# A change to a kernel

A Trainium2 kernel in raw Bass. Each change is traced through the code before it is run; then its result is given, and at the end why.

## The inputs

From the reference program:

~~~python
D_MODEL = 1024
BATCH = 1
SEQ = 256
DEPTH = 1
MEM_LEN = 256
EPS = 1e-6
S5_WIDTH = 512
S5_GROUP = 16
S5_GROUPS = S5_WIDTH // S5_GROUP
S5_STATE = 64
SGU_WIDTH = 1024
SGU_HEADS = 8
SGU_HEAD_DIM = SGU_WIDTH // SGU_HEADS
CHUNK = 128
XATTN_HEADS = 4
XATTN_HEAD_DIM = D_MODEL // XATTN_HEADS
D_FF = ((8 * D_MODEL // 3 + 255) // 256) * 256
OFF_U = S5_WIDTH
OFF_V = OFF_U + SGU_WIDTH
OFF_GA = OFF_V + SGU_WIDTH
OFF_GB = OFF_GA + D_MODEL
IN_COLS = OFF_GB + D_MODEL
DEPTH_2 = 2
GRID_W = 64
CTX_LEN = 256
HEAD_DIM = 64
BRANCH_WIDTH = D_MODEL // 2
FOURIER_GROUP_DIM = 64
FOURIER_GROUPS = BRANCH_WIDTH // FOURIER_GROUP_DIM
CONV_WIDTH = BRANCH_WIDTH
CONV_KERNEL = 31
GQA_Q_HEADS = BRANCH_WIDTH // HEAD_DIM
GQA_GROUP = 4
GQA_KV_HEADS = GQA_Q_HEADS // GQA_GROUP
DIFF_QK_DIM = HEAD_DIM
DIFF_V_DIM = 2 * HEAD_DIM
DIFF_HEADS = BRANCH_WIDTH // DIFF_V_DIM
N_BRANCH = 4
FFN_HIDDEN = -(-8 * D_MODEL // (3 * 256)) * 256
ROPE_BASE = 10000.0
Q_BLOCK = 128
LN_EPS = 1e-5
def setup_inputs(seed=0):
    out = dict(first_inputs(seed))
    for name, value in second_inputs(seed + 1).items():
        if name != "x":
            out[name + "_2"] = value
    return out
def setup_inputs(seed=0):
    import zlib
    import numpy as np
    out = dict(_drawn_inputs(seed))
    spreads = {}
    factors = {'mix_norm_g': 4.762,
     's5_lam_re': 8.0,
     's5_lam_im': 3.506,
     's5_log_step': 3.547,
     's5_b_re': 4.925,
     's5_b_im': 4.935,
     's5_c_re': 4.946,
     's5_c_im': 4.872,
     'sgu_ln_g': 8.0,
     'sgu_ln_b': 8.0,
     'sgu_bias': 7.574,
     'xattn_norm_g': 8.0,
     'mem_norm_g': 8.0,
     'ffn_norm_g': 3.892,
     'norm_mix_2': 8.0,
     'conv_b_2': 8.0,
     'conv_ln_g_2': 8.0,
     'conv_ln_b_2': 8.0,
     'q_norm_2': 8.0,
     'k_norm_2': 8.0,
     'lam_q1_2': 4.222,
     'lam_k1_2': 3.076,
     'lam_q2_2': 3.802,
     'lam_k2_2': 5.47,
     'diff_norm_2': 8.0,
     'norm_ffn_2': 6.851,
     'final_norm_2': 2.904}
    for name, (base, spread) in spreads.items():
        noise = np.random.default_rng([zlib.crc32(name.encode()), seed]).standard_normal(out[name].shape)
        drawn = base * np.exp(spread * noise) if base else spread * noise
        out[name] = __import__('jax').numpy.asarray(drawn.astype(out[name].dtype))
    for name, factor in factors.items():
        out[name] = (out[name] * factor).astype(out[name].dtype)
    return out
~~~

## The kernel

This version passes the check below. Parts that the changes do not touch are left out, as marked.

~~~python
from contextlib import ExitStack
import concourse.bass as bass
from concourse import mybir
import numpy as np
F32 = mybir.dt.float32
F32R = mybir.dt.float32r
ALU = mybir.AluOpType
ACT = mybir.ActivationFunctionType
AX = mybir.AxisListType
P = 128
T = 256
D = 1024
# ... lines 13 to 45 left out
def schedule():
    s = [("glu", 1), ("gate_a", 4), ("proj_a", 2), ("gate_b", 4), ("proj_b", 4),
         ("out", 4), ("mem_q", 4), ("mem_o", 4), ("ffn_up", 22), ("ffn_down", 11)]
    for p in ("c0", "x0", "c1", "x1"):
        if p == "c1":
            s += [(p + k, n) for k, n in (("kv", 1), ("dk", 2), ("dv", 2))]
        else:
            s += [(p + k, n) for k, n in (
                ("conv_u", 2), ("conv_g", 2), ("four", 2), ("q", 2), ("kv", 1), ("dq", 2), ("dk", 2), ("dv", 2),
                ("gate0", 4), ("proj0", 2), ("gate1", 4), ("proj1", 2), ("gate3", 4), ("proj3", 2),
# ... lines 56 to 58 left out
BANKS = {"proj0": ((0, 1), (2, 3)), "gate1": ((0,), (1,), (2,), (0,)), "proj1": ((1, 2), (0, 1)),
# ... lines 60 to 95 left out
DENSE_AT = {x: i for i, x in enumerate([x for x in EARLY if x[0] != "ada"])}
# ... lines 97 to 114 left out
def build(nc, t, out, consts):
    ctx = ExitStack()
    with ctx:
# ... lines 118 to 147 left out
        dft64 = sb("dft64", [P, 2 * P])
# ... lines 149 to 157 left out
        ones = sb("ones", [P, P])
# ... lines 159 to 257 left out
        L = ctx.enter_context(nc.psum_tensor("L", [P, 4, 512], F32))
        M = ctx.enter_context(nc.psum_tensor("M", [P, 4, 512], F32))
# ... lines 260 to 278 left out
        flats_set, dve_step, act_step, pool_step = sem("flats_set"), sem("dve_step"), sem("act_step"), sem("pool_step")
        turned, turned_out = sem("turned"), sem("turned_out")
# ... lines 281 to 300 left out
        qk_sq, qk_sum, qk_ms, qk_root, qk_n, qk_rot, d_rot, kd_dup, kd_dupc = [
            sem(x) for x in ("qk_sq", "qk_sum", "qk_ms", "qk_root", "qk_n", "qk_rot", "d_rot",
# ... lines 303 to 344 left out
        FFN_NORM = {"": 3, "c0": 6, "x0": 8, "x1": 11}
        BEFORE_NORM = {2: "out", 3: "mem_o", 5: "ffn_down", 6: "c0out", 8: "x0out", 10: "x0ffn_down", 11: "x1out",
                       12: "x1ffn_down"}
        NEXT_NORM = {"": 4, "c0": 7, "x0": 9}
        FULL_OF = {"c0": 0, "x0": 1, "x1": 2}
        ROPE_OF = {"x0": 0, "x1": 1}
# ... lines 351 to 463 left out
        def _(sp):
# ... lines 465 to 499 left out
            for name, dst in (("dft64", dft64), ("swap", swap), ("pair_ones", pair_ones)):
# ... lines 501 to 587 left out
        def _(pool):
# ... lines 589 to 593 left out
            nc.gpsimd.memset(ones[:, :], 1.0).then_inc(flats_set, 1)
# ... lines 595 to 652 left out
        def _(pe):
            mm = nc.tensor.matmul
# ... lines 655 to 662 left out
            def product(dst, wh, wr, xh, xr, first, last, skip=False, weights_move=False):
                ops = ((wh, xh), (wh, xr), (wr, xh)) if not weights_move else ((wh, xh), (wr, xh), (wh, xr))
                for i, (w, x) in enumerate(ops):
                    a, b = (x, w) if weights_move else (w, x)
                    ins = mm(dst, a, b, start=first and i == 0, stop=last and i == 2, skip_group_check=skip)
# ... lines 668 to 691 left out
                banks = BANKS[name[2:]][k]
                if q == 0:
                    if name[2:6] == "proj" and k == 0:
                        pe.wait_ge(branch_ready, 2 + 4 * FULL_OF[name[:2]] + BRANCHES.index(name[-1]) + 1)
                    begin(u, UNIT_USES[name, k])
                if name[2:6] == "proj":
                    wh, wr = parts(u, HC)
                    for c in range(HC):
                        ins = product(L[:, banks[q // 2], q % 2 * T:(q % 2 + 1) * T], wh[:, c, q * P:(q + 1) * P],
                                      wr[:, c, q * P:(q + 1) * P], b_high[:, c, :], b_rest[:, c, :], c == 0, c == HC - 1)
                else:
                    wh, wr = parts(u, DC)
                    o, c0 = q // 2, q % 2 * 4
                    for c in range(c0, c0 + 4):
                        ins = product(L[:, banks[0], o * T:(o + 1) * T], wh[:, c, o * P:(o + 1) * P], wr[:, c, o * P:(o + 1) * P],
                                      n_high[:, c, :], n_rest[:, c, :], c == 0, c == DC - 1)
                if q == 3:
                    ins.then_inc(unit_done, 1)
            def whole_units(name, k0, before={}):
                for k in range(k0, COUNT[name]):
                    if k in before:
                        before[k]()
                    for q in range(4):
                        quarter_unit(name, k, q)
            def cols_linear(name, before={}, chunk=None, start=0):
                def one(u, j, k):
                    if isinstance(j, int) and j in before:
                        before[j]()
                    if chunk is not None and u.first == FIRST[name]:
                        first_unit(u, k, name, chunk)
                    else:
                        cols_unit(u, k, name, n_high, n_rest)
                each_unit(pe, name, one, start)
            def rows_linear(name, before={}):
                def one(u, j, k):
                    if j in before:
                        before[j]()
                    begin(u, [(k % 4, uses(name, k, u.turn))])
                    wh, wr = parts(u, DC)
                    for a in range(2):
                        for c in range(DC):
                            ins = product(L[:, k % 4, a * T:(a + 1) * T], wh[:, c, :], wr[:, c, :],
                                          n_high[:, c, a * P:(a + 1) * P], n_rest[:, c, a * P:(a + 1) * P],
                                          c == 0, c == DC - 1, weights_move=True)
                    ins.then_inc(unit_done, 1)
                each_unit(pe, name, one)
            def acc_unit(u, xh, xr, at, first, last):
                wh, wr = parts(u, 2)
                for c in range(2):
                    for o in range(DC):
                        ins = product(L[:, o // 2, o % 2 * T:(o % 2 + 1) * T], wh[:, c, o * P:(o + 1) * P],
                                      wr[:, c, o * P:(o + 1) * P], xh[:, at + c, :] if isinstance(at, int) else xh[:, bass.ds(at + c, 1), :].rearrange("p a t -> p (a t)"),
                                      xr[:, at + c, :] if isinstance(at, int) else xr[:, bass.ds(at + c, 1), :].rearrange("p a t -> p (a t)"),
                                      first and c == 0 and o % 2 == 0, last and c == 1, skip=True)
                ins.then_inc(unit_done, 1)
            def acc_linear(name, xh, xr, before={}):
                first, n = FIRST[name], COUNT[name]
                if 0 in before:
                    before[0]()
                begin(Unit(first), [(b, BANK_USES[name][b]) for b in range(4)])
                acc_unit(Unit(first), xh, xr, 0, True, n == 1)
                turns = (n - 2) // 4
                if turns > 1:
                    with pe.Fori(0, turns) as i:
                        for k in range(1, 5):
                            u = Unit(first + k, i)
                            begin(u, [])
                            acc_unit(u, xh, xr, 8 * i + 2 * k, False, False)
                else:
                    turns = 0
                for k in range(1 + 4 * turns, n):
                    if k in before:
                        before[k]()
                    begin(Unit(first + k), [])
                    acc_unit(Unit(first + k), xh, xr, 2 * k, False, k == n - 1)
            def turn_tokens(rows_ap, done):
                for b in range(4):
                    for c in range(2):
                        for a in range(2):
                            ins = nc.tensor.transpose(M[:, b, c * T + a * P:c * T + (a + 1) * P],
# ... lines 772 to 780 stand in the diff
                    ins = mm(M[:, 0, 0:T], ones[:, :], m[:, c, :], start=c == 0, stop=c == DC - 1)
                ins.then_inc(sum_ready, 1)
                keep_busy(spare)
            def attention(key, before, parts_of, values_of, beside={}, clear={}, between=None):
                tasks = TASKS[key]
                nk = keys_of(key)[1]
                exps, (th, tr) = store_of(key)
                def score(x):
                    if x["g"] >= 2:
                        pe.wait_ge(expd, x["g"] - 1)
                    pe.wait_ge(op_rest, max(NEED[key, "k", x["h"]], NEED[key, "q", x["h"]]))
                    pairs = parts_of(x["h"], x["map"], x["qt"])
                    (kh, kr), (qh, qr) = (split_of(key, what, x["h"]) for what in "kq")
                    for i, (q, kk) in enumerate(pairs):
                        ins = product(score_bank[x["g"] % 2][:, 0:nk], qh[q], qr[q], kh[kk], kr[kk], i == 0, i == len(pairs) - 1)
                    ins.then_inc(scores, 1)
                def score_maps(x, y):
                    if x["g"] >= 2:
                        pe.wait_ge(expd, x["g"])
                    pe.wait_ge(op_rest, max(NEED[key, "k", x["h"]], NEED[key, "q", x["h"]]))
                    (kh, kr), (qh, qr) = (split_of(key, what, x["h"]) for what in "kq")
                    for i, (qq, kk) in enumerate(((qh, kh), (qr, kh), (qh, kr))):
                        for z in (x, y):
                            (q, k), = parts_of(z["h"], z["map"], z["qt"])
                            ins = mm(score_bank[z["g"] % 2][:, 0:nk], qq[q], kk[k], start=i == 0, stop=i == 2)
                            if i == 2:
                                ins.then_inc(scores, 1)
                def turn(i, x):
                    pe.wait_ge(probs, x["group"] + 1)
                    if x["group"] >= 2:
                        pe.wait_ge(probs_T_rest, x["group"] - 1)
                    if i < 4:
                        pe.wait_ge(bank_free[3], after(before, 3))
                    for c in range(nk // P):
                        ins = nc.tensor.transpose(turned_bank[x["group"] % 2][:, c * P:(c + 1) * P],
                                                  exps[(i - x["map"]) % 3][:, c * P:(c + 1) * P], ident[:, :])
                    ins.then_inc(probs_T, 1)
                def values(x):
                    pe.wait_ge(probs_T_rest, x["group"] + 1)
                    pe.wait_ge(op_rest, NEED[key, "v", x["h"]])
                    if x["head"]:
                        pe.wait_ge(o_ready, x["head"])
                    if x["h"] in clear:
                        clear[x["h"]]()
                    vh, vr = split_of(key, "v", x["h"])
                    for dst, sl in values_of(x["h"], head_bank):
                        for c in range(nk // P):
                            ins = product(dst, vh[:, c, sl], vr[:, c, sl], th[:, c, :], tr[:, c, :], c == 0, c == nk // P - 1)
                    ins.then_inc(attended, 1)
                for name, k, q in quarters_at(key, -1):
                    quarter_unit(name, k, q)
                maps = kind_of(key) == "diff"
                if maps:
                    score_maps(tasks[0], tasks[1])
                else:
                    score(tasks[0])
                    score(tasks[1])
                for i, x in enumerate(tasks):
                    if i + 2 < len(tasks) and not maps:
                        score(tasks[i + 2])
                    for name, k, q in quarters_at(key, i):
                        quarter_unit(name, k, q)
                    if i + 2 < len(tasks) and maps and i % 2:
                        score_maps(tasks[i + 1], tasks[i + 2])
                    if between is not None:
                        between(i)
                    if x["whole"]:
                        turn(i, x)
                    if (key, i - 1) in END_OF:
                        values(tasks[i - 1])
                    if i in beside:
                        beside[i]()
                values(tasks[-1])
            def token_sums(k, bank):
                for c in range(DC):
                    pe.wait_ge(sq_ready, 4 * k + c // 2 + 1)
                    ins = mm(L[:, bank, 0:T], ones[:, :], m[:, c, :], start=c == 0, stop=c == DC - 1)
                ins.then_inc(sum_ready, 1)
            def early_begin(x):
                i, d = EARLY_AT[x], DENSE_AT[x]
# ... lines 861 to 864 left out
            def early_cols(x, acts, chunk=None):
                w, bank = early_begin(x)
                if chunk is None:
                    for o in range(2):
                        for c in range(DC):
                            ins = mm(bank[:, o * T:(o + 1) * T], w[:, c, o * P:(o + 1) * P], acts[:, c, :], start=c == 0, stop=c == DC - 1)
                else:
                    for c in range(DC):
                        chunk(c)
                        for o in range(2):
                            ins = mm(bank[:, o * T:(o + 1) * T], w[:, c, o * P:(o + 1) * P], acts[:, c, :],
                                     start=c == 0 and o == 0, stop=c == DC - 1, skip_group_check=True)
                ins.then_inc(early_done, 1)
            def early_rows(x, acts):
                w, bank = early_begin(x)
                for a in range(2):
                    for c in range(DC):
                        ins = mm(bank[:, a * T:(a + 1) * T], acts[:, c, a * P:(a + 1) * P], w[:, c, :], start=c == 0, stop=c == DC - 1)
                ins.then_inc(early_done, 1)
            def modulation(a):
# ... lines 885 to 891 left out
                for q in range(4):
                    ins = mm(L[32 * q:32 * q + 2, 2, :], silu_c[:, kc, :], raw[:, early_slot(i), q * 512:(q + 1) * 512],
                             start=kc == 0, stop=kc == 7, skip_group_check=True)
                ins.then_inc(early_done, 1)
            def late_modulation(kc, slot, dst, done):
                for q in range(4):
                    ins = mm(dst[32 * q:32 * q + 2, :], silu_c[:, kc, :], slot[:, q * 512:(q + 1) * 512],
# ... lines 899 to 918 left out
            def s5_in_product(b):
# ... lines 920 to 925 left out
                for r in range(4):
                    x = (xaR if d else xaT)[32 * r:32 * r + 32, c, :]
                    for i in range(2):
                        ins = mm(M[:, r, i * T:(i + 1) * T], BT[32 * r:32 * r + 32, i, 4 * d + c, :], x, start=True, stop=True)
                ins.then_inc(s5_bu, 1)
            def s5_out_product(b):
                d, c = (1 if b < 4 else 0), b % 4
                pe.wait_ge(s5_w, 4 * (b + 1))
                if b == 0:
                    pe.wait_ge(ms_ready, 2)
                else:
                    pe.wait_ge(s5_yout, b)
                for k, (i, z) in enumerate(zip((0, 0, 1, 1), zset[b % 2])):
                    for r in range(4):
                        ins = mm(L[32 * r:32 * r + 32, 3, 0:T], CT[:, i, 4 * d + c, 32 * r:32 * r + 32], z[:, r, :],
                                 start=k == 0, stop=k == 3, skip_group_check=True)
                ins.then_inc(s5_y, 1)
            def turn_blocks(q, i0):
                for k in range(4):
                    i, nblk = (4 * q + k) // 8, (4 * q + k) % 8
                    if i0 == "b":
                        src = bblk[:, i, 4 * nblk:4 * nblk + 4, :, :].rearrange("p n g c -> p (n g c)")
                    else:
                        src = cblk[:, i, nblk, :, :].rearrange("p g k -> p (g k)")
                    ins = nc.tensor.transpose(M[:, q, k * P:(k + 1) * P], src, ident[:, :])
                ins.then_inc(blocks_turned, 1)
            pe.wait_ge(ident_in, 16)
            pe.wait_ge(x_in, 16)
            turn_tokens(x_rows, tokens_turned)
            token_sums(0, 2)
            pe.wait_ge(params_in, 16 * (len(COLS) + 1 + 4 + 2 * LAYERS))
            nc.tensor.transpose(L[:, 0, 0:NVEC], par[0:NVEC, 0:P], ident[0:NVEC, 0:NVEC])
            nc.tensor.transpose(L[:, 0, P:P + 6], par[0:6, P:2 * P], ident[0:6, 0:6])
            for l in range(LAYERS):
                nc.tensor.transpose(L[:, 1, l * P:l * P + TAPS * HC], par[0:TAPS * HC, (2 + l) * P:(3 + l) * P],
                                    ident[0:TAPS * HC, 0:TAPS * HC])
                ins = nc.tensor.transpose(L[:, 1, 256 + l * 48:256 + (l + 1) * 48], par[0:48, 1024 + l * P:1024 + (l + 1) * P],
                                          ident[0:48, 0:48])
            ins.then_inc(params_turned, 1)
            pe.wait_ge(mem_in, 16)
            pe.wait_ge(x_out, 4)
            turn_tokens(rows2, tokens_turned)
            pe.wait_ge(s5_coef_rows, 1)
            for i in range(5):
                ins = nc.tensor.transpose(L[:, 3, i * TILES:(i + 1) * TILES], rows[:, 11 + i, :], ident[0:TILES, 0:TILES])
            ins.then_inc(s5_bt, 1)
            pe.wait_ge(s5_coef, 1)
            token_sums(1, 3)
            pe.wait_ge(s5_cblk, 4)
            for q in range(4):
                turn_blocks(q, "c")
            pe.wait_ge(params_out, 4)
            modulation(0)
            modulation(1)
            early_cols(("xa", 0), n_x, lambda c: pe.wait_ge(scaled, SCALED[0] + c + 1))
            pe.wait_ge(s5_blk, 6)
            for q in range(4):
                pe.wait_ge(blocks_out, q + 1)
                turn_blocks(q, "b")
            early_cols(("xa", 1), n_x)
            modulation(2)
            modulation(3)
            s5_in_product(0)
            for b in range(8):
                if b:
                    s5_out_product(b - 1)
                for x in EARLY_SCAN[b][0]:
                    early(x)
                if b < 7:
                    s5_in_product(b + 1)
                for x in EARLY_SCAN[b][1]:
                    early(x)
            pe.wait_ge(sgu_in, 16 * 4)
            pe.wait_ge(s5_scan, 64)
            for h in range(SGU_HEADS):
                ins = nc.tensor.transpose(M[:, 2 + h // 4, h % 4 * P:(h % 4 + 1) * P], sgu_raw[:, h, :], ident[:, :])
            ins.then_inc(sgu_turned, 1)
            s5_out_product(7)
            for x in EARLY_END:
                early(x)
# ... lines 1006 to 1011 stand in the diff
            wh, wr = parts(u, HC)
            for o in range(HC):
                for c in range(HC):
                    ins = product(L[:, o // 2, o % 2 * T:(o % 2 + 1) * T], wh[:, c, o * P:(o + 1) * P], wr[:, c, o * P:(o + 1) * P],
                                  b_high[:, c, :], b_rest[:, c, :], c == 0, c == HC - 1)
            ins.then_inc(unit_done, 1)
            pe.wait_ge(ln_ready, 2)
            pe.wait_ge(sgu_w_out, 1)
            for b in range(4):
                for h in range(2 * b, 2 * b + 2):
                    for a in range(2):
                        ins = mm(M[:, b, h % 2 * T + a * P:h % 2 * T + (a + 1) * P], zv[:, a, h * P:(h + 1) * P], sgu_wt[:, h, :],
                                 start=True, stop=True)
                ins.then_inc(sgu_mm, 1)
            pe.wait_ge(ada_row, 4)
            pe.wait_ge(s5_yout, 8)
            pe.wait_ge(n_again, 1)
            cols_linear("gate_a", before=mid_hooks("gate_a"))
# ... lines 1030 to 1036 stand in the diff
            cols_linear("mem_q", chunk=normed_chunk(2))
            evacuated(pe, "mem_q")
            def fill(i):
                pe.wait_ge(fill_in[i % 2], 16 * (i // 2 + 1))
                late_modulation(i, fill_slot[i % 2], L[:, 2, :], fill_done)
            attention("mem", "mem_q",
                      lambda h, mp, qt: [((slice(None), c, slice(qt * P, (qt + 1) * P)), (slice(None), c)) for c in range(2)],
                      lambda h, bank: [(bank[:, d * T:(d + 1) * T], slice(d * P, (d + 1) * P)) for d in range(2)],
                      between=fill)
            def turn_modulation(l, bank):
                pe.wait_ge(ada_rows_in, 16 * 8 * 3)
                if l:
                    pe.wait_ge(late_rows_in, 16 * 8 * 3)
                nc.tensor.transpose(M[:, bank, 0:96], ada_rows[0:96, l, :], ident[0:96, 0:96]).then_inc(mod_turned, 1)
            cols_linear("mem_o", before={1: lambda: turn_modulation(0, 2), 2: lambda: pe.wait_ge(ada_row, ADA_GROUPS)}, chunk=split_chunk(2))
            pe.wait_ge(mod_ready, 1)
            rows_m = m[:, :, :].rearrange("p a t -> p (a t)").rearrange("p (a n) -> p a n", a=2)
            def feed_forward(pre):
                k, next_ = FFN_NORM[pre], NEXT_NORM.get(pre)
                norm(k, 10)
                cols_linear(pre + "ffn_up", chunk=normed_chunk(k))
# ... lines 1058 to 1065 stand in the diff
                full = p != "c1"
                nf = FULL_OF.get(p)
                rx = ROPE_OF.get(p)
                first_chunk = normed_chunk(NORM_OF[p])
                def fourier_heads():
                    evacuated(pe, p + "four")
                    pe.wait_ge(ms_ready, NORM_OF[p] + (2 if p == "c0" else 1))
                    if nf:
                        pe.wait_ge(kd_dupc, num)
                    for c in range(HC):
                        for a in range(2):
                            ins = mm(M[:, c, a * T:(a + 1) * T], oT[:, c, a * P:(a + 1) * P], dft64[:, :], start=True, stop=True)
                    ins.then_inc(four1, 1)
                def fourier_tokens():
                    pe.wait_ge(dft_in, 16 * (nf + 1))
                    pe.wait_ge(four1c, 4 * (nf + 1))
                    for c in range(HC):
                        for i, (a, k) in enumerate(((0, 0), (0, 1), (1, 0), (1, 1))):
                            ins = mm(M[:, c // 2, c % 2 * T:(c % 2 + 1) * T], y1[:, c, a, k * P:(k + 1) * P], dft256[:, k, a, :],
                                     start=i == 0, stop=i == 3)
                    ins.then_inc(four2, 1)
                def turn_v():
                    evacuated(pe, p + "kv")
                    for a in range(2):
                        ins = nc.tensor.transpose(M[:, 3, a * P:(a + 1) * P], oT[:, 0, a * P:(a + 1) * P], ident[:, :])
                    ins.then_inc(k_ready, 1)
                def square_sums():
                    if full:
                        pe.wait_ge(branch_ready, 2 + 4 * nf + 1)
                    pe.wait_ge(qk_sq, num + 1)
                    for c in (range(HC + 1) if full else (HC,)):
                        ins = mm(M[:, c // 2, c % 2 * T:(c % 2 + 1) * T], pair_ones[:, :], t2[:, c, :], start=True, stop=True)
                    ins.then_inc(qk_sum, 1)
                def swap_halves(src, n, bank):
                    for c in range(n):
                        ins = mm(M[:, bank + c // 2, c % 2 * T:(c % 2 + 1) * T], swap[:, :], src[:, c, :], start=True, stop=True)
                    ins.then_inc(qk_rot, 1)
                def double_k(num, h, dst):
                    if PASSES[num][0] in ROPE_OF:
                        pe.wait_ge(d_rot, 3 * ROPE_OF[PASSES[num][0]] + 3)
                    pe.wait_ge(qk_n, num + 1)
                    pe.wait_ge(consts_in, 16 * 5)
                    mm(dst, dup[:, h, :], qk[:, HC, :], start=True, stop=True).then_inc(kd_dup, 1)
                def swap_dq():
                    evacuated(pe, p + "dq")
                    pe.wait_ge(qk_ms, num + 1)
                    swap_halves(dq, HC, 0)
                def swap_dk():
                    evacuated(pe, p + "dk")
# ... lines 1115 to 1120 stand in the diff
                if full:
                    cols_linear(p + "conv_u", chunk=first_chunk)
                    if p == "c0":
                        turn_modulation(1, 1)
                        norm(5)
                    if p == "x1":
                        double_k(num - 1, 0, M[:, 2, 0:T])
                        double_k(num - 1, 1, M[:, 2, T:2 * T])
                    cols_linear(p + "conv_g")
                    cols_linear(p + "four")
                    cols_linear(p + "q")
                    fourier_heads()
                    cols_linear(p + "kv")
                    fourier_tokens()
                    cols_linear(p + "dq", before={1: turn_v})
                    cols_linear(p + "dk", before={1: square_sums})
                    rows_linear(p + "dv")
                else:
# ... lines 1139 to 1144 stand in the diff
                    if k == 2:
                        head_read(1)
                    for c in range(HC):
                        ins = mm(M[:, 3, T:2 * T], ones[:, :], src[:, c, :], start=c == 0, stop=c == HC - 1)
                    ins.then_inc(conv_stc, 1)
                def head_read(k):
                    pe.wait_ge(o_ready, NHEADS[p + "diff"] - DIFF_HEADS + k)
                def head_sums(c):
                    pe.wait_ge(on_sq, 4 * nf + c + 2)
                    head_read(4 if c else 3)
                    for i in range(2):
                        ins = mm(M[:, 3, i * T:(i + 1) * T], ones[:, :], acc[:, c + i, :], start=True, stop=True)
                    ins.then_inc(on_sum, 1)
                def both_k():
                    head_read(2)
                    for h in range(2):
                        double_k(num, h, M[:, 3, h * T:(h + 1) * T])
# ... lines 1162 to 1171 stand in the diff
                    return [((slice(a, a + HEAD), slice(qt * P, (qt + 1) * P)), (slice(a, a + HEAD), slice(None)))]
                attention(p + "diff", p + "proj0", lambda h, mp, qt: head_parts(HEAD * mp, qt),
                          lambda h, bank: [(bank[:, 0:T], slice(0, P))],
                          {0: lambda: conv_sums(1, acc), 6: lambda: conv_sums(2, b_sq), 10: both_k, 14: lambda: head_sums(0)},
                          {0: lambda: pe.wait_ge(conv_n, 3 * nf + 1), 1: lambda: pe.wait_ge(conv_n, 3 * nf + 2),
                           2: lambda: pe.wait_ge(kd_dupc, num + 1), 3: lambda: pe.wait_ge(on_ms, 2 * nf + 1)})
                attention(p + "gqa", p + "proj0", lambda h, mp, qt: head_parts(HEAD * (h % 2), qt),
                          lambda h, bank: [(bank[0:HEAD, 0:T], slice(0, HEAD))], {1: lambda: head_sums(2)},
# ... lines 1180 to 1185 stand in the diff
            for b in range(4):
                half, a = b // 2, b % 2
                pe.wait_ge(scaled, SCALED[12] + 4 * half + 4)
                pe.wait_ge(ms_ready, 13)
                for c in range(4):
                    ins = nc.tensor.transpose(M[:, b, c * P:(c + 1) * P], m[:, 4 * half + c, a * P:(a + 1) * P], ident[:, :])
                ins.then_inc(turned, 1)
        @block.scalar
        def _(act):
            A = nc.scalar.activation
            def linear(name, one, beside={}, start=0):
                def step(u, j, k):
                    ahead_high(act, u, UNITS)
                    if one is not None:
                        act.wait_ge(unit_done, u.count(1))
                        ins = one(j, k, u)
                        if ins is not None:
                            ins.then_inc(bank_free[k % 4], 1)
                    if isinstance(j, int) and j in beside:
                        beside[j]()
                each_unit(act, name, step, start)
            def out_to(name, dst, func=ACT.Copy, scale=1.0, beside={}, start=0):
                linear(name, lambda j, k, u: A(dst[:, 2 * j:2 * j + 2, :].rearrange("p a t -> p (a t)"), L[:, k % 4, :], func,
                                               scale=scale), beside, start)
            def rows_to(name, dst, func=ACT.Copy, beside={}):
                linear(name, lambda j, k, u: A(dst[:, :, j * T:(j + 1) * T], L[:, k % 4, :].rearrange("p (a n) -> p a n", a=2), func),
                       beside)
            def squares_of(k, h):
                if k in (7, 9):
                    act.wait_ge(restored, 16 if k == 7 else 32)
                if k not in BEFORE_NORM:
                    act.wait_ge(h_ready, NORM_H[k])
                for b in range(4):
                    if k in BEFORE_NORM:
                        act.wait_ge(bank_free[b], after(BEFORE_NORM[k], b))
                    A(m[:, 2 * b:2 * b + 2, :], h[:, 2 * b:2 * b + 2, :], ACT.Square).then_inc(sq_ready, 1)
            def root_of(k):
                act.wait_ge(ms_ready, k + 1)
                A(rstd[:, :], rstd[:, :], ACT.Sqrt).then_inc(root_ready, 1)
            def highs_of(k, shift):
                if k >= 4:
                    act.wait_ge(mod_ready, 2 if k >= 9 else 1)
                for c in range(DC):
                    act.wait_ge(scaled, SCALED[k] + c + 1)
                    A(n_high[:, c, :], m[:, c, :], ACT.Identity, bias=shift(c)).then_inc(n_high_ready, 1)
            def norm(k, h, shift, split=True):
                squares_of(k, h)
                root_of(k)
                if split:
                    highs_of(k, shift)
            def split_high_of(src, sem_, base, scale=1.0):
                for b in range(4):
                    act.wait_ge(sem_, base + b + 1)
                    A(n_high[:, 2 * b:2 * b + 2, :], src[:, 2 * b:2 * b + 2, :], ACT.Copy, scale=scale).then_inc(n_high_ready, 1)
            def gate_out(name, k):
                nf, at = FULL_OF[name[:2]], BRANCHES.index(name[-1])
                act.wait_ge(merged, 8 + 16 * nf + (4 * (at - 1) + k + 1 if at else 0))
                act.wait_ge(unit_done, FIRST[name] + k + 1)
                bank = BANKS[name[2:]][k][0] if at else k
                A(gate[:, 2 * k:2 * k + 2, :].rearrange("p a t -> p (a t)"), L[:, bank, :], ACT.Tanh,
                  scale=0.5).then_inc(bank_free[bank], 1)
            def unit_ended(name, k, more=True):
                if name[2:6] == "gate":
                    gate_out(name, k)
                if more:
                    ahead_high(act, Unit(FIRST[name] + k + 1), UNITS)
            def attention(key, beside={}):
                nk = keys_of(key)[1]
                exps, (th, tr) = store_of(key)
                tasks = TASKS[key]
                def split(at):
                    for what, h, x, _ in SPLITS[key, at]:
                        if what != "v" and x["g"]:
                            act.wait_ge(scores, x["g"])
                        if what == "v" and x["head"]:
                            act.wait_ge(attended, x["head"])
                        src = operand(key, what, h)
                        A(split_of(key, what, h)[0], src, ACT.Copy).then_inc(op_high, 1)
                def exponentials(i, x):
                    act.wait_ge(neg_max, x["g"] + 1)
# ... lines 1266 to 1339 left out
            def early(x):
# ... lines 1341 to 1348 left out
                bank = L[:, DENSE_AT[x] % 2, :]
                if name == "zv":
                    A(zv[:, 0, k * T:(k + 1) * T], bank[:, 0:T], ACT.Gelu_apprx_tanh, accum_out=soft[:, 0, k:k + 1])
                    A(zv[:, 1, k * T:(k + 1) * T], bank[:, T:2 * T], ACT.Gelu_apprx_tanh, accum_out=soft[:, 1, k:k + 1]).then_inc(early_out, 1)
                    return
                if name == "mem_v":
                    dst, src = mem_v[:, :, k * T:(k + 1) * T], bank.rearrange("p (a n) -> p a n", a=2)
                else:
                    to = {"xa": xaT, "zu": zu, "mem_k": mem_kT}[name]
                    dst, src = to[:, 2 * k:2 * k + 2, :].rearrange("p a t -> p (a t)"), bank
# ... lines 1359 to 1441 left out
            def feed_forward(pre, h, shift):
                norm(FFN_NORM[pre], h, shift)
                if pre == "":
                    act.wait_ge(n_ready, NREADY[3] + DC)
                    act.dma_start(rows_m, t["ctx_2"][0].rearrange("(a p) n -> p a n", p=P)).then_inc(ctx_in, 16)
                base = FC // 2 * HID_OF[pre]
# ... lines 1448 to 1459 left out
                first, n = FIRST[pre + "ffn_up"], COUNT[pre + "ffn_up"]
# ... lines 1461 to 1477 left out
                k = NEXT_NORM.get(pre)
                if k is None:
                    linear(pre + "ffn_down", None)
                else:
                    linear(pre + "ffn_down", None, {8: lambda: squares_of(k, hx if pre == "c0" else hc),
# ... lines 1483 to 1486 left out
            for num, (p, l, s) in enumerate(PASSES):
                h = hc if s else hx
                own = 2 if s else 0
                full, nf, rx = p != "c1", FULL_OF.get(p), ROPE_OF.get(p)
                kk = T if s else 0
                ch = slice(0, HC + 1) if full else slice(HC, HC + 1)
                def doubled_out(num, bank):
                    at = T * PASSES[num][2]
                    act.wait_ge(kd_dup, 2 * num + 2)
                    A(kdup[:, :, at:at + T], M[:, bank, :].rearrange("p (h t) -> p h t", h=2), ACT.Copy).then_inc(kd_dupc, 1)
# ... lines 1497 to 1499 left out
                if full:
# ... lines 1501 to 1506 left out
                    out_to(p + "conv_g", t1, ACT.Sigmoid, beside={0: lambda: doubled_out(num - 1, 2)} if p == "x1" else {})
# ... lines 1508 to 1524 left out
                def roots():
                    act.wait_ge(qk_ms, num + 1)
# ... lines 1527 to 1570 left out
                out_to(p + "gate0", gate, ACT.Tanh, scale=0.5)
                linear(p + "proj0", None)
                act.wait_ge(v_ready, num + 1)
                if rx is not None:
                    act.wait_ge(d_rot, 3 * rx + 3)
                if p != "x1":
                    act.wait_ge(spilled, 16 * (nf + 1))
                attention(p + "diff", {2: conv_squares, 8: conv_sqrt, 10: conv_silu,
                                       11: lambda: doubled_out(num, 3),
                                       13: lambda: (head_square(0), head_square(1)), 15: lambda: head_square(2)})
                act.wait_ge(kd_dupc, num + 1)
# ... lines 1582 to 1600 left out
        def _(dve):
# ... lines 1602 to 1666 left out
            def merge_unit(name, k):
# ... lines 1668 to 1670 left out
                for x, (bank, used) in enumerate(UNIT_USES[name, k]):
# ... lines 1672 to 1678 left out
                    V.scalar_tensor_tensor(g if at else mm_, g, 1.0, L[:, bank, :], ALU.add, ALU.mult).then_inc(bank_free[bank], 1)
                    dve.wait_ge(bank_free[bank], used + 1)
# ... lines 1681 to 1797 left out
            def token_mean(k, bank):
                dve.wait_ge(sum_ready, k + 1)
                V.tensor_scalar(rstd[:, :], L[:, bank, 0:T], 1.0 / D, EPS, ALU.mult, ALU.add).then_inc(ms_ready, 1)
# ... lines 1801 to 1952 left out
            def modulation_out(l, bank):
                dve.wait_ge(mod_turned, l + 1)
                for s in range(2):
                    link(V.tensor_tensor(mod[:, l, s * 48:(s + 1) * 48], M[:, bank, s * 48:(s + 1) * 48], b_ada[:, l, :], ALU.add))
# ... lines 1957 to 1979 left out
            attention("mem", lambda h, bank: V.tensor_copy(o_mem[:, 2 * h:2 * h + 2, :].rearrange("p a t -> p (a t)"), bank))
            n_split(o_mem, NHIGH_EVENTS["o_mem"])
            add_to_h("mem_o", hx, one, {1: lambda: modulation_out(0, 2)})
            def feed_forward(pre, h, gain, shift, out_gain):
                norm(FFN_NORM[pre], h, gain, shift)
                first, cnt = FIRST[pre + "ffn_up"], COUNT[pre + "ffn_up"]
                base = FC // 2 * HID_OF[pre]
# ... lines 1987 to 2021 left out
                name = pre + "ffn_down"
                if pre == "":
                    turn_out(hc, 0)
                next_ = NEXT_NORM.get(pre)
                if next_ is None:
                    linear(name)
                else:
                    p_ = [x for x in PASSES if NORM_OF[x[0]] == next_][0]
                    g_, s_ = mix_gain(*p_[1:]), mix_shift(*p_[1:])
                    linear(name, beside={8: lambda: mean_of(next_),
                                         9: lambda: (inverse_root(next_), norm_chunks(next_, hc if p_[2] else hx, g_, s_))})
# ... lines 2033 to 2047 left out
            for num, (p, l, s) in enumerate(PASSES):
                h = hc if s else hx
                own, kk = (2, T) if s else (0, 0)
                full, nf, rx = p != "c1", FULL_OF.get(p), ROPE_OF.get(p)
                def b_split(src):
                    V.tensor_tensor(b_rest[:, :, :], src, b_high[:, :, :].bitcast(F32), ALU.subtract).then_inc(branch_ready, 1)
                def v_out():
                    dve.wait_ge(k_ready, num + 1)
                    V.tensor_copy(vrow[:, own:own + 2, :], M[:, 3, 0:T].rearrange("p (a n) -> p a n", a=2)).then_inc(v_ready, 1)
                banks = ((0, 0, 2), (1, 2, 2), (2, 4, 1)) if full else ((2, 4, 1),)
                def mean_squares():
                    dve.wait_ge(qk_sum, num + 1)
                    for b, c0, w in banks:
                        link(V.tensor_scalar(t2[:, c0:c0 + w, :].rearrange("p a t -> p (a t)"), M[:, b, 0:w * T], 1.0 / HEAD, EPS, ALU.mult, ALU.add))
                    dve.sem_inc(qk_ms, 1)
                def normed(c):
                    dve.wait_ge(qk_root, num + 1)
# ... lines 2065 to 2094 left out
                def rotate_q():
                    dve.wait_ge(qk_rot, 3 * rx + 3)
# ... lines 2097 to 2099 left out
                def rotated_q():
                    V.tensor_tensor(qk, qk, t2, ALU.add).then_inc(d_rot, 1)
                def rotate_d(i, src, dst):
                    dve.wait_ge(consts_in, 16 * 5)
                    dve.wait_ge(qk_rot, 3 * rx + 1 + i)
# ... lines 2105 to 2107 left out
                    V.tensor_tensor(dst, src, oT, ALU.add).then_inc(d_rot, 1)
# ... lines 2109 to 2152 left out
                if rx is not None:
                    linear(p + "gate0", beside={0: lambda: (rotate_d(0, dq, dq), taps(21, 1)), 1: lambda: (normed(1), taps(22, 1)),
# ... lines 2155 to 2157 left out
                else:
                    linear(p + "gate0", beside={0: lambda: (normed(1), taps(21, 2)), 1: lambda: (normed(2), taps(23, 2)),
# ... lines 2160 to 2176 left out
                attention(p + "diff", lambda h_, bank: V.tensor_copy(oT[:, h_, :], bank[:, 0:T]), lam[:, l, 5:6],
                          {1: conv_centre, 7: conv_mean_square, 9: conv_scale, 11: conv_split, 15: lambda: head_means(0)})
                def gqa_out(h_, bank):
                    a = HEAD * (h_ % 2)
                    return V.tensor_copy(og[a:a + HEAD, h_ // 2, :], bank[0:HEAD, 0:T])
# ... lines 2182 to 2207 left out
def shape_constants():
# ... lines 2209 to 2212 left out
    dft64 = np.concatenate([np.where(same64, np.cos(ang64), 0), np.where(same64, -np.sin(ang64), 0)], 1) / 8
# ... lines 2214 to 2230 left out
    out = dict(ident=np.eye(P), dft64=dft64, dft256=dft256, rope=rope, swap=swap, dup=dup, pair_ones=same64 * 1.0, masks=masks)
# ... lines 2232 to 2248 left out
~~~

## The check

Each version is built for the chip and then run in the instruction-level simulator with its race detector on. The run must end, and the outputs must be finite and agree with the reference within bounds. A version can fail by a data race, a semaphore race, a deadlock, NaN or inf, wrong values, a read of memory that it has not written, or a refusal by the build. The simulator fills memory that was never written with NaN and refuses most reads of bytes that still belong to an earlier tile. The race detector takes semaphore waits and drains, with what follows from them, as order. Queue order serves between TensorE's matmuls and transposes, except in the row-tile case below; on another engine it does not order a compute instruction's write after an earlier compute instruction's read, whatever the distance. It also counts as data races, when nothing orders them, two engines on one PSUM bank and 32-partition quadrant, reads included; two matmuls from different row tiles of one tiling mode into one bank and quadrant; and two Pool instructions in which different Q7 cores both read or both write the same 16 partitions, the cores being counted from each operand's start partition. A wait on an engine's compute instruction covers its earlier compute instructions. Most reads of SBUF or PSUM bytes last written under another tensor's name are refused, padding included.

## Change 1, to the kernel above

~~~diff
--- before.py
+++ after.py
@@ -772,9 +772,9 @@
                                                       rows_ap[:, a, (2 * b + c) * P:(2 * b + c + 1) * P], ident[:, :])
                     ins.then_inc(done, 1)
             rows2 = gate[:, :, :].rearrange("p a t -> p (a t)").rearrange("p (a n) -> p a n", a=2)
-            def keep_busy(n):
+            def keep_busy(n, bank=1):
                 for _ in range(n):
-                    mm(M[:, 1, 0:T], ones[:, :], dft64[:, :], start=True, stop=True)
+                    mm(M[:, bank, 0:T], ones[:, :], dft64[:, :], start=True, stop=True)
             def norm(k, spare=0):
                 for c in range(DC):
                     pe.wait_ge(sq_ready, 4 * k + c // 2 + 1)
@@ -1006,6 +1006,7 @@
             pe.wait_ge(consts_in, 16 * 3)
             pe.wait_ge(early_out, len(DENSE_AT))
             name = "glu"
+            keep_busy(5)
             pe.wait_ge(branch_ready, 1)
             u = Unit(FIRST[name])
             begin(u, [(0, BANK_USES[name][0]), (1, BANK_USES[name][1])])
@@ -1030,7 +1031,9 @@
             pe.wait_ge(branch_ready, 2)
             acc_linear("proj_a", b_high, b_rest, before=mid_hooks("proj_a"))
             cols_linear("gate_b", before=mid_hooks("gate_b"))
+            keep_busy(2)
             cols_linear("proj_b", before=mid_hooks("proj_b"), chunk=split_chunk(0))
+            keep_busy(2)
             cols_linear("out", before=mid_hooks("out"), chunk=split_chunk(1))
             norm(2, 6)
             mid("norm", 2)
@@ -1058,8 +1061,12 @@
                 if pre == "":
                     pe.wait_ge(ctx_in, 16)
                     turn_tokens(rows_m, turned)
+                if pre:
+                    keep_busy(2)
                 pe.wait_ge(hid_ready, FC // 2 * (HID_OF[pre] + 1))
                 acc_linear(pre + "ffn_down", hid_high, hid_rest, before={9: lambda: norm(next_)} if next_ else {})
+                if next_:
+                    keep_busy(4)
             feed_forward("")
             for num, (p, l, s) in enumerate(PASSES):
                 own = 0 if s == 0 else 2
@@ -1115,6 +1122,8 @@
                     pe.wait_ge(v_ready, num + 1)
                     swap_halves(t1, HC, 2)
                 def swap_qk():
+                    pe.wait_ge(d_rot, 3 * rx + 1)
+                    keep_busy(6, 0)
                     pe.wait_ge(qk_n, num + 1)
                     pe.wait_ge(d_rot, 3 * rx + 2)
                     swap_halves(qk, HC + 1, 0)
@@ -1139,6 +1148,7 @@
                     cols_linear(p + "kv", chunk=first_chunk)
                     cols_linear(p + "dk", before={0: lambda: norm(10), 1: turn_v})
                     rows_linear(p + "dv", before={1: square_sums})
+                    keep_busy(2)
                     continue
                 def conv_sums(k, src):
                     pe.wait_ge(conv_st, 2 * nf + k)
@@ -1162,10 +1172,15 @@
                 if rx is not None:
                     cols_linear(p + "gate0", before={0: swap_dq, 1: swap_dk})
                     whole_units(p + "proj0", 0, before={0: swap_qk})
+                    keep_busy(18, 3)
                     pe.wait_ge(d_rot, 3 * rx + 3)
                 else:
-                    cols_linear(p + "gate0")
+                    def stay_busy():
+                        pe.wait_ge(qk_ms, num + 1)
+                        keep_busy(2)
+                    cols_linear(p + "gate0", before={2: stay_busy, 3: stay_busy})
                     whole_units(p + "proj0", 0)
+                    keep_busy(2)
                 pe.wait_ge(qk_n, num + 1)
                 pe.wait_ge(v_ready, num + 1)
                 def head_parts(a, qt):
@@ -1180,6 +1195,7 @@
                           {0: lambda: pe.wait_ge(on_ms, 2 * nf + 2)})
                 whole_units(p + "gate2", 2)
                 whole_units(p + "proj2", 0)
+                keep_busy(5)
                 cols_linear(p + "out", chunk=split_chunk(3 + nf))
                 feed_forward(p)
             norm(12)
~~~

### Trace

1. The hunks, in order.
 - h1: `keep_busy` gains `bank=1`. It writes `M[:, bank, 0:T]` from `ones` and `dft64`, 256 fp32 columns with start and stop set.
 - h2: 5 dummies in M bank 1 before the glu wait on `branch_ready`.
 - h3: 2 in bank 1 before `proj_b`, 2 before `out`.
 - h4: in `feed_forward`, 2 in bank 1 if `pre`, and 4 after `ffn_down` if `next_`.
 - h5: `swap_qk` gains a wait `d_rot >= 3*rx+1` and 6 dummies in bank 0.
 - h6: c1 gets 2 in bank 1 after `dv`.
 - h7: rope passes get 18 in bank 3 after `proj0`. c0 gets `stay_busy` at gate0 units 2 and 3 (wait `qk_ms`, 2 in bank 1), and 2 more after `proj0`.
 - h8: 5 in bank 1 after `proj2`.

2. Legality. `ones` is [128,128] and `dft64` is [128,256], so the output is 256 columns, half of one 2 KiB bank. The existing call `norm(2, 6)` passes `spare` positionally to `keep_busy(spare)`, so it still means bank 1. No semaphore is incremented by a dummy, so no counts shift. The dummy values must never be read, and no other engine may be on that bank and quadrant. The Trainium skill's PSUM page says any two engines on one bank and quadrant collide, so each site needs the last reader of its bank ordered before it.

3. Can a dummy break an open accumulation? Per that page, the start flag clears the written bits of the whole bank. The linears accumulate in L, and the dummies go to M. Sums in M bank 0 by `norm` finish within `norm`. One possible exception is the `mid` hooks (step 6).

4. h2. Is `dft64` loaded? `pe.wait_ge(consts_in, 16 * 3)` stands just above, and the loads loop over dft64, swap and pair_ones. `ones` was already read by `token_sums`. The PE last wrote bank 1 in `s5_in_product(7)`, `M[:, r, ...]` with r=1. The PE then waited `s5_scan >= 64` (8 blocks × 8) before overwriting banks 2 and 3 with the sgu transposes, and `s5_out_product(7)` waited `s5_w >= 32`, which depends on the finished scan. Earlier `turn_blocks` copies precede all of this. The sgu transposes stay in banks 2 and 3, so their reader is not disturbed. The scan bodies are not printed; the existing reuse of M on the same wait supports the reading that all four banks are released.

5. h3, the sgu reader. `sgu_mm` fills banks 0 to 3, including bank 1 for b=1. Could its reader still be running before `proj_b`? `gate_a`, `proj_a` and `gate_b` stand in between, and the reader after `sgu_mm` is not printed. Bank 1 is likely released by then.

6. h3, the hooks. `mid_hooks("gate_b")`, `("proj_b")` and `("out")` call code that is left out, and `late_modulation` takes a `dst`. L is fully used by `proj_a` and by the cols units, so `dst` may be an M bank. Is it bank 1? The existing sequence is `norm(2, 6)` followed by `mid("norm", 2)`: it writes banks 0 and 1 in the middle of the same hook series. A group open in bank 1 across that point would already lose its bits. That points to banks 2 or 3, without excluding a group that ends in bank 1 earlier. The deciding lines are not printed.

7. h4, pre="". `turn_tokens(rows_m, turned)` fills all M banks for `turn_out(hc, 0)`. The first new call is skipped because `pre` is empty, so nothing overwrites the tokens. The second runs after `acc_linear`. There n=11 and turns=(11-2)//4=2, so the loop covers k=1..8 and the tail is k=9, 10; `before[9]` runs `norm(4)`. It waits `sq_ready` up to 4*4+4=20. ACT's squares of `hc` follow `h_ready >= NORM_H[4]`, one wait before reading all eight chunks, so `hc` was completely copied out of M. Bank 1 is free for the 4 dummies.

8. h4, the other passes. For c0, x0 and x1, `norm(k, 10)` already put 10 dummies in bank 1 at the start of `feed_forward`, and `ffn_up` touches L only. Nothing printed reads M bank 1 in between. `norm(7)` and `norm(9)` use bank 0, which DVE may be reading while dummies run in bank 1: different banks. For c0 the following `turn_modulation(1, 1)` belongs to the pass after `norm(4)`; it writes bank 1 on the PE queue after the dummies, and PE matmuls complete in issue order. Its reader is finished before any later bank-1 write, through `ms_ready >= NORM_OF[p] + 2` in `fourier_heads`.

9. h5. In a rope pass `swap_dq` writes banks 0 and 1, `swap_dk` banks 2 and 3. DVE's `rotate_d(0, ...)` reads its share, then `V.tensor_tensor(dst, src, oT, ALU.add).then_inc(d_rot, 1)` raises d_rot to 3rx+1; a wait on that instruction covers DVE's earlier reads. The 6 dummies in bank 0 then meet DVE reading at most banks 2 and 3. `swap_halves(qk, HC + 1, 0)` overwrites bank 0 on the PE afterwards. For rx=0 the values are 1 then 2; for rx=1, 4 then 5. The added wait is weaker than the one already there at the same place, so it cannot deadlock.

10. h7, rope. Bank 3 was last written by `swap_dk` and read before d_rot 3rx+2, which `swap_qk` waited on. `swap_halves(qk, 5, 0)` covers c//2 = 0, 0, 1, 1, 2, so bank 3 is not among those DVE's `rotate_q` reads. `turn_v`'s bank 3 data was released by `v_ready >= num+1` in `swap_dk`. `conv_sums`, `double_k` and `head_sums` write bank 3 only later, inside attention. Choosing bank 1 here would have met `rotate_q`; bank 3 does not.

11. h7, c0. `square_sums` writes banks 0, 1 and 2. `mean_squares` reads (0,0,2), (1,2,2), (2,4,1) and then `dve.sem_inc(qk_ms, 1)`, after linked operations. `stay_busy` waits qk_ms >= 1. Can this hang? DVE's gate0 beside 0 is `normed(1)`, which waits `qk_root`, made by ACT's `roots` after `qk_ms`. So `mean_squares` is needed by unit 0's beside, and PE has issued units 0 and 1 before stopping at 2. No cycle appears. `num` in the closure is read while the same pass is traced. After `proj0`, bank 1 has no new user in c0, and attention writes it later on the same queue.

12. h6. In c1 `square_sums` runs for c=4 only, M bank 2; `turn_v` is in bank 3, `norm(10)` in bank 0. Bank 1 has no reader pending. In x1, `double_k` uses bank 2.

13. h8. Attention may use bank 1 for scores or head outputs; the bank tables are not printed. `proj2` with k=0, q=0 waits `branch_ready` for its own branch, which needs `og` finished and split. That comes after every head copy, hence after the score and transpose readers too. The dummies follow `proj2`, so any bank assignment is released. Full 128-row dummies and the K=64 score tiles are different tiling modes.

14. Weighing. Every printed reader of banks 0, 1 and 3 is closed by a wait the PE has passed. The riskiest new accesses are the pair in `swap_qk`, closed by `pe.wait_ge(d_rot, 3 * rx + 1)`, and the h3 dummies beside the unprinted hooks, supported only by `norm(2, 6)`. The forecast is a pass; the remaining risk is a bank race or a cleared modulation sum at h3.

Verdict before the run: it passes the check (chance of passing: 80 in 100).

### Result

The version passed the check. It also gave the right result on a Trainium2 chip.

## Why change 1 passed

A near version failed with a data race:

~~~text
PsumBankConflict: PSUM bank conflict (core 0): DVE READ(M) and the earlier PE WRITE(M) both use PSUM bank 5, partitions 0-31, and nothing orders them: the earlier instruction is PE instruction #3311 and engine DVE is only synchronized with PE instructions through #3301.
Prior Instruction I-4223 :  PE Matmult out=[dt.float32@M_set+512:[[2048, 128], [1, 256]]] in=[dt.float32@dft64_set:[[256, 128], [1, 256]], dt.float32@ones_set:[[128, 128], [1, 128]]] start_tensor_calc=True stop_tensor_calc=True tile_size=(128, 128) tile_position=(0, 0) 
[cut]
~~~

From that version to this one:

~~~diff
--- before.py
+++ after.py
@@ -1062,5 +1062,6 @@
                     pe.wait_ge(ctx_in, 16)
                     turn_tokens(rows_m, turned)
-                keep_busy(2)
+                if pre:
+                    keep_busy(2)
                 pe.wait_ge(hid_ready, FC // 2 * (HID_OF[pre] + 1))
                 acc_linear(pre + "ffn_down", hid_high, hid_rest, before={9: lambda: norm(next_)} if next_ else {})
~~~

The easiest place to break is `feed_forward("")`. There `turn_tokens(rows_m, turned)` has just filled all four M banks with transposed context tokens, and DVE copies them out in `turn_out(hc, 0)`. A dummy from `keep_busy(2)` would write `M[:, 1, 0:T]`, the columns of bank 1 that hold a token chunk, with no wait between the transposes and the dummy. The line `if pre:` skips the call exactly when `pre` is empty.

The near version lacked that guard. Its message shows the PE matmul of `dft64` and `ones` into `M_set+512` (M bank 1, PSUM bank 5), instruction #3311, against a DVE read of M, with DVE synchronized only through #3301. Likely #3301 is the last bank-1 transpose: eight more follow for banks 2 and 3, then the two dummies, ending at #3311. The rule, two engines on one bank and quadrant with no order, comes from the check and the PSUM page.

In the later passes no tokens stand in M there, and `norm(k, 10)` already ran dummies in bank 1. The four dummies after the first `ffn_down` follow `norm(4)`, whose `sq_ready` wait reaches 20. ACT's squares of `hc` come after `h_ready`, likely raised once the tokens are copied out; its increment and `NORM_H` are not printed.

The trace in hindsight. The forecast was right. Step 7 decided it: the first call "is skipped because `pre` is empty, so nothing overwrites the tokens", which is the near version's fault. Step 14 nevertheless ranked `swap_qk` and h3 as riskiest and did not name the `if pre:` guard. Steps 4, 5, 6 and 13 rested partly on left-out lines: the scan bodies, the reader after `sgu_mm`, the `mid_hooks` destinations and the attention bank tables. Step 7 also leaned on the unprinted `NORM_H` value. The pass settles those doubts for the check: no reported conflict in bank 1 at h2, h3 or h8, and no modulation sum damaged beyond the bounds. The chip result was also right.

To carry over. When filler matmuls write a fixed PSUM bank inside a helper shared by several passes, check each pass separately for data that another engine has still to read from that bank, especially where one branch fills it just before.
